# A change to a kernel

A Trainium2 kernel in Tile. Each change is traced through the code before it is run; then its result is given, and at the end why.

## The inputs

From the reference program:

~~~python
D_MODEL = 2048
BATCH = 1
SEQ = 256
DEPTH = 1
CHUNK = 64
MEM_TOKENS = 256
NORM_EPS = 1e-6
GDN_HEAD_DIM = 128
GDN_WIDTH = D_MODEL // 2
GDN_HEADS = GDN_WIDTH // GDN_HEAD_DIM
GDN_CONV = 4
GDN_COLS = 4 * GDN_WIDTH + 2 * GDN_HEADS
RWKV_HEAD_DIM = 64
RWKV_WIDTH = D_MODEL - GDN_WIDTH
RWKV_HEADS = RWKV_WIDTH // RWKV_HEAD_DIM
RWKV_DECAY_RANK = 64
RWKV_AAA_RANK = 64
RWKV_GATE_RANK = 160
RWKV_GN_EPS = 64e-5
RWKV_COLS = 3 * RWKV_WIDTH + RWKV_DECAY_RANK + RWKV_AAA_RANK + RWKV_GATE_RANK
IN_PROJ_COLS = GDN_COLS + RWKV_COLS
XA_HEADS = 4
XA_HEAD_DIM = D_MODEL // XA_HEADS
D_FF = 4 * D_MODEL
HEAD_DIM = 64
MIX_WIDTH = D_MODEL
N_HEADS_A = (MIX_WIDTH // 2) // HEAD_DIM
N_HEADS_B = (MIX_WIDTH // 2) // HEAD_DIM
WIDTH_A = N_HEADS_A * HEAD_DIM
WIDTH_B = N_HEADS_B * HEAD_DIM
IN_WIDTH = 4 * WIDTH_A + 4 * WIDTH_B
DILATED_CONFIGS = ((128, 1), (512, 4), (2048, 16))
NUM_BUCKETS = 32
T5_MAX_DISTANCE = 1024
GRID_W = 64
NA_ROWS = 8
NA_COLS = 16
LN_EPS = 1e-5
def setup_inputs(seed=0):
    out = dict(first_inputs(seed))
    for name, value in second_inputs(seed + 1).items():
        if name != "x":
            out[name + "_2"] = value
    return out
def setup_inputs(seed=0):
    import zlib
    import numpy as np
    out = dict(_drawn_inputs(seed))
    spreads = {}
    factors = {'norm_mix': 2.908,
     'gdn_norm_w': 7.2,
     'rwkv_w2': 8.0,
     'rwkv_a0': 3.337,
     'rwkv_k_k': 24.762,
     'rwkv_k_a': 7.113,
     'rwkv_ln_w': 8.0,
     'rwkv_ln_b': 29.225,
     'norm_xattn': 8.0,
     'norm_mem': 8.0,
     'norm_mlp': 3.443,
     'norm_final': 2.847,
     't5_bias_2': 7.823,
     'na_rpb_2': 5.115,
     'ln_bias_2': 2.842}
    for name, (base, spread) in spreads.items():
        noise = np.random.default_rng([zlib.crc32(name.encode()), seed]).standard_normal(out[name].shape)
        drawn = base * np.exp(spread * noise) if base else spread * noise
        out[name] = __import__('jax').numpy.asarray(drawn.astype(out[name].dtype))
    for name, factor in factors.items():
        out[name] = (out[name] * factor).astype(out[name].dtype)
    return out
~~~

## The kernel

This version passes the check below. Parts that the changes do not touch are left out, as marked.

~~~python
import math
from contextlib import ExitStack
import numpy as np
import concourse.bass as bass
import concourse.tile as tile
from concourse import mybir
F32 = mybir.dt.float32
F32R = mybir.dt.float32r
AF = mybir.ActivationFunctionType
ALU = mybir.AluOpType
AX = mybir.AxisListType
PSUM = bass.MemoryType.PSUM
DRAM = bass.MemoryType.DRAM
T = 256
D = 2048
ALPHA = 2.0 ** 0.25
C_DECAY = 0.5 * math.exp(-0.5)
K_ID, K_TRI, K_TRI2, K_BLK, K_ONE, K_SEL, K_MH, K_PH, K_X0, K_END = (
    0, 128, 256, 385, 513, 641, 643, 659, 675, 931)
def shape_constants():
    c = np.zeros((128, K_END), np.float32)
    t = np.arange(128)
    c[:, K_ID:K_ID + 128] = np.eye(128)
    c[:, K_TRI:K_TRI + 128] = t[:, None] <= t[None, :]
    c[:, K_TRI2:K_TRI2 + 129] = (t[:, None] < np.arange(129)[None, :]).astype(np.float32) - (t[:, None] < 64)
    c[:, K_BLK:K_BLK + 128] = (t[:, None] // 64) == (t[None, :] // 64)
    c[:, K_ONE:K_ONE + 128] = 1.0
    c[:, K_SEL:K_SEL + 2] = (t[:, None] // 64) == np.arange(2)[None, :]
    c[:, K_MH:K_MH + 16] = -0.5
    c[:, K_PH:K_PH + 16] = 0.5
# ... lines 31 to 36 left out
    start = np.clip(ci - 8, 0, 48)
    ok = (ci[None, :] >= start[:, None]) & (ci[None, :] < start[:, None] + 16)
    na = np.where(ok, 0.0, -1e30).astype(np.float32)
    nam = np.tile(na, (2, 4))
    rel = np.arange(-255, 256)
    n = np.abs(rel)
    large = 8 + (np.log(np.maximum(n, 1) / 8) / np.log(1024 / 8) * 8).astype(np.int64)
    large = np.minimum(large, 15)
    bucket = (rel > 0) * 16 + np.where(n < 8, n, large)
    cnt = (n <= 64).astype(int) + (n % 4 == 0) + (n % 16 == 0)
    hot = np.zeros((33, 512), np.float32)
    hot[bucket, np.arange(511)] = 1.0
    hot[32, :511] = np.where(cnt > 0, np.log(np.maximum(cnt, 1)), -1e30)
    return {"cst": c, "hot": hot, "nam": nam}
def block_kernel(tc, a, out, dbg=None, stop=99):
    nc = tc.nc
    ctx = ExitStack()
    dbg = dbg or {}
    def pool(name, space=None):
        kw = {"space": space} if space is not None else {"reuse_waits": "tile"}
        return ctx.enter_context(tc.tile_pool(name=name, bufs=1, **kw))
    def open_pool(name, side=None):
        cm = tc.tile_pool(name=name, bufs=1, side=side, reuse_waits="tile")
        return cm.__enter__(), lambda: cm.__exit__(None, None, None)
    fix = pool("fix")
    PS = {}
    def psum_phase(mm_bufs):
        if PS:
            PS["close"]()
        cm = tc.tile_pool(name="ps", bufs=1, space=PSUM, reuse_waits="tile")
        PS.update(pool=cm.__enter__(), close=lambda: cm.__exit__(None, None, None), mm=mm_bufs)
    psum_phase(3)
    dr = pool("dr", DRAM)
    def dump(name, ap):
        if name in dbg:
            nc.sync.dma_start(out=dbg[name], in_=ap)
    def mm(o, l, r, start=True, stop=True):
        nc.tensor.matmul(o, l, r, start=start, stop=stop)
    def act(o, i, f=AF.Copy, **kw):
        nc.scalar.activation(o, i, f, **kw)
    def tt(o, x, y, op, eng=None):
        (eng or nc.vector).tensor_tensor(out=o, in0=x, in1=y, op=op)
    def ts(o, x, s1, op0, s2=None, op1=None, eng=None):
        if op1 is None:
            (eng or nc.vector).tensor_scalar(out=o, in0=x, scalar1=s1, scalar2=None, op0=op0)
        else:
            (eng or nc.vector).tensor_scalar(out=o, in0=x, scalar1=s1, scalar2=s2, op0=op0, op1=op1)
    def stt(o, x, s, y, op0, op1):
        nc.vector.scalar_tensor_tensor(out=o, in0=x, scalar=s, in1=y, op0=op0, op1=op1)
    MUL, ADD, SUB, MAX, MIN = ALU.mult, ALU.add, ALU.subtract, ALU.max, ALU.min
    def pst(shape, name):
        return PS["pool"].tile(shape, F32, name=name, tag="ps", bufs=8 - PS["mm"])
    def mmt(shape, name):
        return PS["pool"].tile(shape, F32, name=name, tag="mm", bufs=PS["mm"])
    def pieces(src, tiles):
        with tc.high_priority():
            for q in range(4):
                nc.sync.dma_start(out=tiles[q], in_=src[0].rearrange("(t p) d -> p t d", p=128)[:, :, 512 * q:512 * q + 512])
        return lambda t, q: tiles[q][:, t, :]
    cst = fix.tile([128, K_END], F32, name="cst")
    nc.scalar.dma_start(out=cst[:, 0:128], in_=a["cst"][:, 0:128])
    xnp, close_xn = open_pool("xn")
    xq = pieces(a["x"], [xnp.tile([128, 2, 512], F32, name=f"xn{q}") for q in range(4)])
# ... lines 100 to 107 left out
    xinit = cst[:, K_X0:K_X0 + 256]
    def tr(o, i):
        n = i.shape[0]
        nc.tensor.transpose(o, i, ident[0:n, 0:n])
    def powc(o, i, e):
        nc.gpsimd.tensor_tensor(out=o, in0=i, in1=e, op=ALU.pow)
    def load_tok(src, dst):
        for t in range(2):
            for q in range(2):
                nc.sync.dma_start(out=dst[t][:, q * 1024:(q + 1) * 1024],
                                  in_=src[0, t * 128:(t + 1) * 128, q * 1024:(q + 1) * 1024])
    def rstd(src, name):
        ss = fix.tile([128, 2, 4], F32, name="ss", tag="ss", bufs=2)
        for q in range(4):
            for t in range(2):
                junk = fix.tile([128, 512], mybir.dt.bfloat16, name="junk", tag="junk", bufs=1)
                act(junk, src(t, q), AF.Square, accum_out=ss[:, t, q:q + 1])
        ms = fix.tile([128, 2], F32, name="ms", tag="ms", bufs=2)
        nc.vector.tensor_reduce(out=ms, in_=ss, axis=AX.X, op=ADD)
        ts(ms, ms, 1.0 / D, MUL, 1e-6, ADD)
        r = fix.tile([128, 2], F32, name=name)
        powc(r, ms, mhalf[:, 0:2])
        return r
    def row_bcast(r, where, name):
        p = pst([128, T], "rbp")
        for t in range(2):
            mm(p[:, t * 128:(t + 1) * 128], r[:, t:t + 1].to_broadcast([128, 128]), ident)
        o = where.tile([128, T], F32, name=name)
        act(o, p)
        return o
    def act_tiles(where=None, bufs=12):
        hs, ls = [], []
        for _ in range(4):
            h = (where or fix).tile([128, 4, T], F32R, name="ah", tag="act", bufs=bufs)
            l = (where or fix).tile([128, 4, T], F32R, name="al", tag="act", bufs=bufs)
            hs += [h[:, i, :] for i in range(4)]
            ls += [l[:, i, :] for i in range(4)]
        return hs, ls
    def split(src, h, l, scale=None):
        if scale is None:
            act(h, src)
            tt(l, src, h.bitcast(F32), SUB)
        else:
            act(h, src, scale=scale)
            stt(l, src, scale, h.bitcast(F32), MUL, SUB)
    def by_tok(h):
        return lambda t, q: h[t][:, q * 512:(q + 1) * 512]
    def transposed(src, gain, hs, ls, kts, new=None):
        for k in kts:
            p = (new or pst)([128, T], "tp")
            for t in range(2):
                tr(p[:, t * 128:(t + 1) * 128], src(t, k // 4)[:, (k % 4) * 128:(k % 4) * 128 + 128])
            split(p, hs[k], ls[k], gain[:, k:k + 1])
    pr1 = fix.tile([80, 128], F32, name="pr1")
    for i, n in enumerate(("norm_mix", "norm_mem", "norm_xattn", "norm_mlp", "norm_final")):
        src = a[n] if n == "norm_final" else a[n][0]
        nc.scalar.dma_start(out=pr1[16 * i:16 * i + 16, :], in_=src.rearrange("(r c) -> r c", c=128))
    pr2 = fix.tile([96, 128], F32, name="pr2")
    nc.scalar.dma_start(out=pr2, in_=a["gdn_conv_w"][0].rearrange("s (r c) -> (s r) c", c=128))
    pr3 = fix.tile([75, 128], F32, name="pr3")
    nc.gpsimd.memset(pr3, 0.0)
    nc.scalar.dma_start(out=pr3[0:26, :], in_=a["rwkv_mu"][0, 0:3328].rearrange("(r c) -> r c", c=128))
    nc.scalar.dma_start(out=pr3[26:27, 96:128], in_=a["rwkv_mu"][0:1, 3328:3360])
    for i, n in enumerate(("rwkv_k_k", "rwkv_k_a", "rwkv_r_k", "rwkv_ln_w", "rwkv_ln_b", "rwkv_a0")):
        src = a[n][0].rearrange("h c -> (h c)") if n == "rwkv_r_k" else a[n][0]
        nc.scalar.dma_start(out=pr3[27 + 8 * i:35 + 8 * i, :], in_=src.rearrange("(r c) -> r c", c=128))
    nc.scalar.dma_start(out=cst[:, 128:], in_=a["cst"][:, 128:])
    par = []
    for i, p in enumerate((pr1, pr2, pr3)):
# ... lines 177 to 179 left out
        o = fix.tile([128, n], F32, name=f"par{i}")
# ... lines 181 to 186 left out
    omu = fix.tile([128, 27], F32, name="omu")
    ts(omu, mu, -1.0, MUL, 1.0, ADD)
    ka2 = fix.tile([128, 8], F32, name="ka2")
    ts(ka2, p_ka, 0.5, MUL)
    ka1 = fix.tile([128, 8], F32, name="ka1")
    ts(ka1, p_ka, -0.5, MUL, 1.0, ADD)
    nkk2 = fix.tile([128, 8], F32, name="nkk2")
    ts(nkk2, p_kk, -0.5, MUL)
    a02 = fix.tile([128, 8], F32, name="a02")
    ts(a02, p_a0, 0.5, MUL)
    def bcast(name, src, n):
        t = fix.tile([128, n], F32, name=name)
        nc.scalar.dma_start(out=t, in_=src.partition_broadcast(128))
        return t
# ... lines 201 to 203 left out
    def piece(W, r0, nk, cols):
        n = sum(c[1] for c in cols)
        with tc.high_priority():
            raw = fix.tile([128, nk, n], F32, name="raw", tag="raw", bufs=3)
            for c0, m, d in cols:
                nc.sync.dma_start(out=raw[:, :, d:d + m],
                                  in_=W[r0:r0 + nk * 128, c0:c0 + m].rearrange("(k p) n -> p k n", p=128))
            hi = fix.tile([128, nk, n], F32R, name="whi", tag="whi", bufs=3)
            lo = fix.tile([128, nk, n], F32R, name="wlo", tag="wlo", bufs=3)
            act(hi, raw)
            tt(lo, raw, hi.bitcast(F32), SUB)
        return hi, lo
    def ws(W, cols, xh, xl, emit, kts=None, r0=0):
        n = sum(c[1] for c in cols) // 128
        acc = [mmt([128, 2, T], "acc") for _ in range((n + 1) // 2)]
        kts = kts or list(range(len(xh)))
        nk = 2
        for i in range(0, len(kts), nk):
            hi, lo = piece(W, r0 + kts[i] * 128, nk, cols)
            for c in range(n):
                o = acc[c // 2][:, c % 2, :]
                cc = slice(c * 128, c * 128 + 128)
                for j in range(nk):
                    k = kts[i + j]
                    mm(o, hi[:, j, cc], xh[k], start=(i + j == 0 and c % 2 == 0), stop=False)
                    mm(o, hi[:, j, cc], xl[k], start=False, stop=False)
                    mm(o, lo[:, j, cc], xh[k], start=False, stop=(i + j == len(kts) - 1 and (c % 2 == 1 or c == n - 1)))
        with tc.high_priority():
            for c in range(n):
                emit(c, acc[c // 2][:, c % 2, :])
    def as_(W, c0, xh, xl, emit, kts=None, r0=0):
        acc = [mmt([128, 512], "acc") for _ in range(2)]
        kts = kts or list(range(len(xh)))
        nk = 2
        for i in range(0, len(kts), nk):
            hi, lo = piece(W, r0 + kts[i] * 128, nk, [(c0, 512, 0)])
            for t in range(2):
                tk = slice(t * 128, t * 128 + 128)
                for j in range(nk):
                    k = kts[i + j]
                    mm(acc[t], xh[k][:, tk], hi[:, j, :], start=(i + j == 0), stop=False)
                    mm(acc[t], xh[k][:, tk], lo[:, j, :], start=False, stop=False)
                    mm(acc[t], xl[k][:, tk], hi[:, j, :], start=False, stop=(i + j == len(kts) - 1))
        with tc.high_priority():
            for t in range(2):
                emit(t, acc[t])
    xh, xl = act_tiles()
    mix = [fix.tile([128, 4, T], F32, name="mix", tag="act", bufs=12) for _ in range(4)]
    w_in = a["w_in"][0]
    O_R = 4112
    transposed(xq, gains["mix"], xh, xl, range(16))
    r0 = rstd(xq, "r0")
    rB0 = row_bcast(r0, fix, "rB0")
    close_xn()
    work_p, close_work = open_pool("work")
    def wk(shape, name, bufs=1, dt=F32):
        return work_p.tile(shape, dt, name=name, tag=name, bufs=bufs)
    rp, close_rk = open_pool("rwkv")
    def rk(shape, name, bufs=1, dt=F32):
        return rp.tile(shape, dt, name=name, tag=name, bufs=bufs)
    r0h = fix.tile([128, 2], F32, name="r0h")
    ts(r0h, r0, 0.5, MUL)
    def shifted(o, p, m, b0=0):
        n = p.shape[0]
        y = wk([128, T], "ey", bufs=2)[b0:b0 + n]
        tt(y, p, rB0[b0:b0 + n], MUL)
        act(o, y, scale=omu[b0:b0 + n, m:m + 1])
        stt(o[:, 1:T], y[:, 0:T - 1], mu[b0:b0 + n, m:m + 1], o[:, 1:T], MUL, ADD)
    thw = rk([128, T], "thw")
    sg2 = thw[96:128]
    wa = rk([128, T], "wa")
    sg1 = rk([128, T], "sg1")
    abT = wk([16, T], "tha")
    nc.gpsimd.memset(thw[64:65, :], 1.0)
    def emit_lora(c, p):
        if c == 0:
            shifted(wa, p, 24)
            act(thw[0:64, :], wa[0:64, :], AF.Tanh)
        elif c == 1:
            shifted(sg1, p, 25)
            act(sg1, sg1, AF.Tanh, scale=0.5)
            ts(sg1, sg1, 1.0, ADD)
        else:
            shifted(sg2, p[96:128, :], 26, 96)
            act(sg2, sg2, AF.Tanh, scale=0.5)
# ... lines 289 to 291 left out
    ab = fix.tile([128, 2, 16], F32, name="ab")
# ... lines 293 to 296 left out
    def small(name, shape=(128, 2, 8)):
        return fix.tile(list(shape), F32, name=name)
# ... lines 299 to 310 left out
    ts(s1, ax, 2.0, ADD)
    nc.vector.reciprocal(out=s1, in_=s1)
    tt(s1, s1, ax, MUL)
    tt(s2, s1, s1, MUL)
    ts(pl, s2, 1.0 / 17, MUL)
    for d in (15, 13, 11, 9, 7, 5, 3):
        stt(pl, pl, 1.0 / d, s2, ADD, MUL)
    stt(pl, pl, 1.0, s1, ADD, MUL)
    ts(xa, xa, 0.0, MAX)
    stt(pl, pl, 2.0, xa, MUL, ADD)
    g = small("g")
    for c in range(2):
        tt(g[:, c, :], pl[:, c, :], nea, MUL)
    gg, eg, neg_eg, tail = small("gg"), small("eg"), small("neg_eg"), small("tail", (128, 8))
    gp = pst([128, 3, 8], "gp")
    for c in range(2):
        mm(gp[:, c, :], tri, g[:, c, :])
    mm(gp[:, 2, :], ones, g[:, 0, :])
    nc.vector.tensor_copy(gg, gp[:, 0:2, :])
    act(eg, gg, AF.Exp)
    ts(neg_eg, eg, -1.0, MUL)
    tt(tail, gp[:, 2, :], gg[:, 0, :], SUB)
    act(tail, tail, AF.Exp)
    def inverse_blocks(nt):
        scr1 = dr.tile([8, 4, 32, 32], F32, name="scr1", tag="scr1", bufs=2)
        for b in range(4):
            nc.sync.dma_start(out=scr1[:, b].rearrange("p j i -> j p i"),
                                in_=nt[32 * b:32 * b + 32, :, 32 * b:32 * b + 32])
        nb = wk([128, 32, 32], "nb")
        for q in range(4):
            nc.sync.dma_start(out=nb[32 * q:32 * q + 32, :, :], in_=scr1.rearrange("p b j i -> (p b) j i"))
        X = wk([128, 8, 32], "X")
        tmp = wk([128, 8, 32], "Xt")
        nc.vector.tensor_copy(X, xinit.rearrange("p (u i) -> p u i", u=8))
        for k in range(31):
            n, m = 31 - k, k // 4 + 1
            tt(tmp[:, 0:m, 0:n], X[:, 0:m, k:k + 1].to_broadcast([128, m, n]),
               nb[:, k:k + 1, k + 1:32].to_broadcast([128, m, n]), MUL)
            tt(X[:, 0:m, k + 1:32], X[:, 0:m, k + 1:32], tmp[:, 0:m, 0:n], ADD)
        scr2 = dr.tile([32, 32, 32], F32, name="scr2", tag="scr2", bufs=2)
        for q in range(4):
            nc.sync.dma_start(out=scr2.rearrange("b (u q) i -> q b u i", q=4)[q], in_=X[32 * q:32 * q + 32, :, :])
        xt = wk([128, 8, 32], "xt")
        for b in range(4):
            nc.sync.dma_start(out=xt[32 * b:32 * b + 32, :, :],
                                in_=scr2.rearrange("(p b) c i -> b c p i", b=4)[b])
        return xt
    def inverse(nt, xt, tt_out):
        xd = wk([128, 8, 32], "Xt")
        nc.vector.transpose(out=xd, in_=xt)
        ty = wk([128, 8, 64], "ty")
        t64, y2 = ty[0:64], ty
        nc.gpsimd.memset(t64[0:32, :, 32:64], 0.0)
        nc.gpsimd.memset(tt_out, 0.0)
        for b in range(2):
            nc.gpsimd.tensor_copy(t64[32 * b:32 * b + 32, :, 32 * b:32 * b + 32], xd[32 * b:32 * b + 32, :, :])
        for b in range(4):
            nc.gpsimd.tensor_copy(tt_out[32 * b:32 * b + 32, :, 32 * b:32 * b + 32], xt[32 * b:32 * b + 32, :, :])
        py = pst([128, 8, 32], "py")
        y = wk([128, 8, 32], "X")
        for p in range(8):
            for q in range(2):
                e, o = slice(64 * q, 64 * q + 32), slice(64 * q + 32, 64 * q + 64)
                mm(py[o, p, :], nt[e, p, o], xd[e, p, :])
        for q in range(2):
            o = slice(64 * q + 32, 64 * q + 64)
            nc.vector.tensor_copy(y[o], py[o])
        pz = pst([128, 8, 32], "pz")
        for p in range(8):
            for q in range(2):
                e, o = slice(64 * q, 64 * q + 32), slice(64 * q + 32, 64 * q + 64)
                mm(pz[e, p, :], y[o, p, :], xt[o, p, :])
            mm(pz[32:64, p, :], xt[32:64, p, :], y[32:64, p, :])
        for q in range(2):
            e = slice(64 * q, 64 * q + 32)
            nc.vector.tensor_copy(tt_out[e, :, 64 * q + 32:64 * q + 64], pz[e])
        nc.vector.tensor_copy(t64[32:64, :, 0:32], pz[32:64])
        py2 = pst([128, 8, 64], "py2")
        for p in range(8):
            mm(py2[64:128, p, :], nt[0:64, p, 64:128], t64[:, p, :])
        nc.vector.tensor_copy(y2[64:128], py2[64:128])
        pz2 = pst([64, 8, 64], "pz2")
        for p in range(8):
            mm(pz2[:, p, :], y2[64:128, p, :], tt_out[64:128, p, 64:128])
        nc.vector.tensor_copy(tt_out[0:64, :, 64:128], pz2)
    rT, kT, vT = {}, {}, {}
    def emit_rkv(dst, name, m0):
        def f(c, p):
            t = rk([128, T], name, bufs=4)
            shifted(t, p, m0 + c)
            dst[m0 % 8 + c] = t
        return f
    def rwkv_quarter(qt):
        cts = (2 * qt, 2 * qt + 1)
        c0 = 256 * qt
        w2a = rk([128, 256], "w2a")
        nc.scalar.dma_start(out=w2a[0:64, :], in_=a["rwkv_w2"][0, :, c0:c0 + 256])
        nc.scalar.dma_start(out=w2a[64:65, :], in_=a["rwkv_w0"][:, c0:c0 + 256])
        a2t = rk([128, 256], "a2t")
        nc.scalar.dma_start(out=a2t[64:128, :], in_=a["rwkv_a2"][0, :, c0:c0 + 256])
        g2a = rk([128, 256], "g2a")
        nc.scalar.dma_start(out=g2a, in_=a["rwkv_g2"][0, 0:128, c0:c0 + 256])
        g2b = w2a[96:128]
# ... lines 414 to 420 left out
        AR = wk([128, 2, 2, 2, 128], "wA", bufs=2)
        BK = wk([128, 2, 2, 2, 128], "wB", bufs=2)
# ... lines 423 to 426 left out
        for i, ct in enumerate(cts):
            cc = slice(i * 128, i * 128 + 128)
            k, r, v = kT[ct], rT[ct], vT[ct]
            cp = pst([128, 2, 129], "cp")
            for c in range(2):
                mm(cp[:, c, :], wt[:, c, i * 128:(i + 1) * 128], tri2)
            P = wk([128, 2, 129], "P")
            Q = wk([128, 2, 129], "Q")
# ... lines 435 to 454 left out
            tt(AR[:, i, :, 1, :], v2(r), P[:, :, 1:129], MUL)
            stt(tha, tha, 1.0, k, ADD, MUL)
            stt(BK[:, i, :, 0, :], v2(tha), nkk2[:, ct:ct + 1], Q[:, :, 1:129], MUL, MUL)
            tt(BK[:, i, :, 1, :], v2(kp), Q[:, :, 1:129], MUL)
            stt(sq, r, p_rk[:, ct:ct + 1], kp, MUL, MUL)
            bp = pst([128, T], "bp")
            mm(bp, blk1, sq)
            tt(bon[:, i, :], bp, v, MUL)
        rn2 = wk([128, 2, 4], "rn2", bufs=2)
        ts(rn2, ssp, 1e-6, ADD)
        nc.vector.reciprocal(out=rn2, in_=rn2)
        nt = wk([128, 8, 128], "nt", bufs=2)
        for h1 in range(2):
            pn = pst([128, 2, 2, 128], "pn")
            e = slice(64 * h1, 64 * h1 + 64)
            for i in range(2):
                for c in range(2):
                    mm(pn[:, i, c, :], BK[e, i, c, 0, :], AR[e, i, c, 0, :])
            for i in range(2):
                for c in range(2):
                    h = 2 * i + h1
                    act(nt[:, c * 4 + h, :], pn[:, i, c, :], scale=rn2[:, c, h:h + 1])
        yield
        xt = inverse_blocks(nt)
        yield
        tinv = wk([128, 8, 128], "tinv")
        inverse(nt, xt, tinv)
        vtok = wk([128, 2, 4, 64], "p2d")
        vp = pst([128, 2, 256], "vp")
        for c in range(2):
            for i, ct in enumerate(cts):
                tr(vp[:, c, i * 128:(i + 1) * 128], vT[ct][:, c * 128:(c + 1) * 128])
        nc.vector.tensor_copy(vtok, vp.rearrange("p c (h n) -> p c h n", h=4))
        bk_tok = wk([128, 2, 4, 64], "p2e")
        btok, ktok = bk_tok[:, 0], bk_tok[:, 1]
        bkp = pst([128, 2, 256], "bkp")
        for w in range(2):
            for i in range(2):
                tr(bkp[:, w, i * 128:(i + 1) * 128], BK[:, i, 0, w, :])
        tt(btok, bkp[:, 0, :].rearrange("p (h n) -> p h n", h=4),
           rn2[:, 0, :].unsqueeze(2).to_broadcast([128, 4, 64]), MUL)
        act(ktok, bkp[:, 1, :].rearrange("p (h n) -> p h n", h=4))
        zs = wk([128, 2, 128], "zs")
        nc.gpsimd.memset(zs, 0.0)
        onp = pst([128, 2, 2, 128], "onp")
        for c in range(2):
            L = []
            for h in range(4):
                i, e = h // 2, slice(64 * (h % 2), 64 * (h % 2) + 64)
                lp = pst([128, 3, 128], "lp")
                mm(lp[:, 0, :], BK[e, i, c, 0, :], AR[e, i, c, 1, :])
                mm(lp[:, 1:3, :], BK[e, i, c, 1, :], AR[e, i, c, :, :])
                l = wk([128, 3, 128], "L", bufs=4)
                act(l[:, 0, :], lp[:, 0, :], scale=rn2[:, c, h:h + 1])
                act(l[:, 1:3, :], lp[:, 1:3, :])
                nc.gpsimd.affine_select(out=l[:, 0:3:2, :], in_=l[:, 0:3:2, :], pattern=[[0, 2], [1, 128]],
                                        compare_op=ALU.is_ge, fill=0.0, base=0, channel_multiplier=-1)
                nc.gpsimd.affine_select(out=l[:, 1, :], in_=l[:, 1, :], pattern=[[1, 128]],
                                        compare_op=ALU.is_ge, fill=0.0, base=-1, channel_multiplier=-1)
                L.append(l)
            rp_ = pst([128, 4, 64], "rp_")
            for h in range(4):
                if c == 1 and h % 2 == 0:
                    mm(rp_[:, h:h + 2, :], AR[:, h // 2, 1, 0, :], zs[:, h // 2, :], stop=False)
                mm(rp_[:, h, :], L[h][:, 1, :], vtok[:, c, h, :], start=(c == 0), stop=(c == 0 or h % 2 == 1))
            rs = wk([128, 4, 64], "rs")
            act(rs, rp_)
            up = pst([128, 4, 64], "up")
            for h in range(4):
                mm(up[:, h, :], tinv[:, c * 4 + h, :], rs[:, h, :])
            us = wk([128, 4, 64], "us")
            nc.vector.tensor_copy(us, up)
            op = pst([128, 4, 64], "op")
            for h in range(4):
                if c == 1 and h % 2 == 0:
                    mm(op[:, h:h + 2, :], AR[:, h // 2, 1, 1, :], zs[:, h // 2, :], stop=False)
                mm(op[:, h, :], L[h][:, 0, :], us[:, h, :], start=(c == 0), stop=False)
                mm(op[:, h, :], L[h][:, 2, :], vtok[:, c, h, :], start=False, stop=(c == 0 or h % 2 == 1))
            if c == 0:
                zp = pst([128, 2, 64], "zp")
                for h in range(4):
                    i, e = h // 2, slice(64 * (h % 2), 64 * (h % 2) + 64)
                    mm(zp[e, i, :], btok[:, h, :], us[:, h, :], stop=False)
                    mm(zp[e, i, :], ktok[:, h, :], vtok[:, 0, h, :], start=False)
                for h1 in range(2):
                    e = slice(64 * h1, 64 * h1 + 64)
                    tt(zs[e, :, e], zp[e], zsc[e].unsqueeze(2).to_broadcast([64, 2, 64]), MUL)
            mean = wk([128, 4], "mean", bufs=2)
            nc.vector.tensor_reduce(out=mean, in_=op, axis=AX.X, op=ADD)
# ... lines 544 to 561 left out
    gq, gk, gv = {}, {}, {}
# ... lines 563 to 579 left out
    def emit_z(h0):
        def f(t, p):
            z = wk([128, 4, 128], "z", bufs=2)
            zf = z.rearrange("p h n -> p (h n)")
            th = wk([128, 512], "zth")
            act(th, p, AF.Tanh, scale=r0h[:, t:t + 1])
            stt(zf, th, 1.0, p, ADD, MUL)
            tt(z, z, normw.unsqueeze(1).to_broadcast([128, 4, 128]), MUL, eng=nc.gpsimd)
            zs_[h0, t] = z
        return f
    def gdn_half(hf):
# ... lines 591 to 620 left out
        powc(hirk, nrm[:, :, 1, :], ph)
        ts(hirk, hirk, 0.5, MUL)
        powc(rqd, rq2, ph)
        tt(rqd, rqd, r0h.unsqueeze(2).to_broadcast([128, 2, 4]), MUL)
        cst_ = wk([128, 4], "cstail", bufs=2)
        tt(cst_, cs[:, 0, :], tail[:, h0:h0 + 4], MUL)
        nt = wk([128, 8, 128], "nt", bufs=2)
        at = wk([128, 8, 128], "wB", bufs=2)
        for c in range(2):
            cc = slice(c * 128, c * 128 + 128)
            for i in range(0, 4, 2):
                p = pst([128, 2, 2, 128], "gram")
                for j in range(2):
                    h = h0 + i + j
                    mm(p[:, j, 0, :], gk[h][:, cc], gk[h][:, cc])
                    mm(p[:, j, 1, :], gk[h][:, cc], gq[h][:, cc])
                for j in range(2):
                    q = c * 4 + i + j
                    stt(nt[:, q, :], p[:, j, 0, :], ncs[:, c, i + j:i + j + 1], gam[:, c, i + j, :], MUL, MUL)
                    stt(at[:, q, :], p[:, j, 1, :], cs[:, c, i + j:i + j + 1], gam[:, c, i + j, :], MUL, MUL)
            tt(at[:, 4 * c:4 * c + 4], at[:, 4 * c:4 * c + 4], tri.unsqueeze(1).to_broadcast([128, 4, 128]), MUL,
               eng=nc.gpsimd)
        yield
        xt = inverse_blocks(nt)
        yield
        tinv = wk([128, 8, 128], "tinv")
        inverse(nt, xt, tinv)
        vs = [wk([128, 4, 128], n) for n in ("p2a", "p2b")]
        for c in range(2):
            p = pst([128, 4, 128], "vsp")
            for i, h in enumerate(hs):
                tr(p[:, i, :], gv[h][:, c * 128:(c + 1) * 128])
            tt(vs[c], p, hirk[:, c, :].unsqueeze(2).to_broadcast([128, 4, 128]), MUL)
        ktl = wk([128, 4, 128], "p2c")
        p = pst([128, 4, 128], "ktp")
        for i, h in enumerate(hs):
            tr(p[:, i, :], gk[h][:, 0:128])
        tt(ktl, p, cst_.unsqueeze(2).to_broadcast([128, 4, 128]), MUL)
        S = wk([128, 4, 128], "p2d")
        for c in range(2):
            if c == 0:
                rhs = vs[0]
            else:
                p = pst([128, 4, 128], "ks")
                for i, h in enumerate(hs):
                    mm(p[:, i, :], gk[h][:, 128:256], S[:, i, :])
                rhs = vs[1]
                for i, h in enumerate(hs):
                    stt(rhs[:, i, :], p[:, i, :], neg_eg[:, 1, h:h + 1], rhs[:, i, :], MUL, ADD)
            p = pst([128, 4, 128], "ug")
            for i in range(4):
                mm(p[:, i, :], tinv[:, c * 4 + i, :], rhs[:, i, :])
            U = wk([128, 4, 128], "p2e")
            act(U, p)
            o = wk([128, 4, 128], "og")
            if c == 0:
# ... lines 677 to 679 left out
                nc.vector.tensor_copy(S, p)
            else:
                p = pst([128, 4, 128], "qs")
                for i, h in enumerate(hs):
# ... lines 684 to 688 left out
            if c == 0:
                nc.vector.tensor_copy(o, p)
            else:
                tt(o, p, o, ADD)
            sso = wk([128, 4], "sso", bufs=2)
# ... lines 694 to 699 left out
            tt(sso, sso, rqd[:, c, :], MUL)
            z = zs_[h0, c]
            for i in range(4):
                stt(o[:, i, :], o[:, i, :], sso[:, i:i + 1], z[:, i, :], MUL, MUL)
            p = pst([128, 4, 128], "ot")
            for i in range(4):
                tr(p[:, i, :], o[:, i, :])
            act(mix[hf][:, :, c * 128:c * 128 + 128], p)
    def chunks_g(hf):
        o = 512 * hf
        ws(w_in, [(1024 + o, 512, 0)], xh, xl, emit_conv(gk, "gk", 8 + 4 * hf))
        ws(w_in, [(o, 512, 0)], xh, xl, emit_conv(gq, "gq", 4 * hf))
        ws(w_in, [(2048 + o, 512, 0)], xh, xl, emit_conv(gv, "gv", 16 + 4 * hf))
        as_(w_in, 3072 + o, xh, xl, emit_z(4 * hf))
    def chunks_r(hf):
        o = O_R + 512 * hf
        ws(w_in, [(o + 1024, 512, 0)], xh, xl, emit_rkv(kT, "kT", 8 + 4 * hf))
        ws(w_in, [(o, 512, 0)], xh, xl, emit_rkv(rT, "rT", 4 * hf))
        ws(w_in, [(o + 2048, 512, 0)], xh, xl, emit_rkv(vT, "vT", 16 + 4 * hf))
    def step(u):
        next(u, None)
    g0, q0, q1, q2, q3, g1 = (gdn_half(0), rwkv_quarter(0), rwkv_quarter(1), rwkv_quarter(2), rwkv_quarter(3),
                              gdn_half(1))
    chunks_g(0)
    step(g0), step(g0)
    chunks_r(0)
    step(q0), step(g0), step(q0)
    step(q1), step(q0), step(q1)
    chunks_r(1)
    step(q2), step(q1), step(q2)
    step(q3), step(q2), step(q3)
    chunks_g(1)
    step(g1), step(q3), step(g1)
    close_rk()
    if stop <= 2:
        step(g1)
        for k in range(16):
            dump(f"mix{k}", mix[k // 4][:, k % 4, :])
        close_work()
        PS["close"]()
        ctx.close()
        return
    mq = pieces(a["mem"], [fix.tile([128, 2, 512], F32, name="raw", tag="raw", bufs=3) for _ in range(4)])
    mh, ml = act_tiles()
    with tc.high_priority():
        transposed(mq, gains["mem"], mh, ml, range(16), mmt)
        rm = rstd(mq, "rm")
    kmp, close_km = open_pool("kmem", "right")
    rBm = row_bcast(rm, kmp, "rBm")
    kmem = [kmp.tile([128, 4, T], F32, name=f"kmem{n}") for n in range(4)]
    for n in range(4):
        def emit_k(c, p, n=n):
            tt(kmem[n][:, c, :], p, rBm, MUL)
        ws(a["xattn_wk"][0], [(512 * n, 512, 0)], mh, ml, emit_k)
    step(g1)
    close_work()
    hp = pool("h")
    h = [hp.tile([128, D], F32, name=f"h{t}") for t in range(2)]
    load_tok(a["x"], h)
    vmp, close_vm = open_pool("vmem", "right")
    vmem = [vmp.tile([128, D], F32, name=f"vmem{t}") for t in range(2)]
    for n in range(4):
        def emit_v(t, p, n=n):
            act(vmem[t][:, 512 * n:512 * n + 512], p, scale=rm[:, t:t + 1])
        as_(a["xattn_wv"][0], 512 * n, mh, ml, emit_v)
    psum_phase(4)
    ap2, close_ap2 = open_pool("act2")
    mxh, mxl = act_tiles(ap2, 8)
    for i in (2, 3, 0, 1):
        for k in range(4):
            split(mix[i][:, k, :], mxh[4 * i + k], mxl[4 * i + k])
    hh, hl = act_tiles()
    def add_h(n):
        def f(t, p):
            s = slice(512 * n, 512 * n + 512)
            tt(h[t][:, s], p, h[t][:, s], ADD)
        return f
    for n in range(4):
# ... lines 778 to 790 left out
    scx = fix.tile([128, 2], F32, name="scx")
    ts(scx, rx, 512.0 ** -0.5, MUL)
    oh, ol = act_tiles(ap2, 8)
    t5 = xp.tile([33, 16], F32, name="t5")
    nc.gpsimd.memset(t5[32:33, :], 1.0)
    nc.scalar.dma_start(out=t5[0:32, :], in_=a["t5_bias_2"])
    hot = xp.tile([33, 512], F32, name="hot")
# ... lines 798 to 800 left out
    row = xp.tile([16, 512], F32, name="t5row")
    act(row, p)
    ta = dr.tile([16, 128 * 511 + 256], F32, name="ta")
    nr = xp.tile([112, 127], F32, name="narow")
    nc.gpsimd.memset(nr, 0.0)
    for hd in range(16):
        nc.gpsimd.dma_start(out=nr[7 * hd:7 * hd + 7, 48:79], in_=a["na_rpb_2"][0, hd, 4:11, :])
    LN_ = 7 * 127
    tn = dr.tile([16, 64 * LN_ + 512], F32, name="tn")
    def bias_rows(hd):
        nc.gpsimd.dma_start(out=ta[hd:hd + 1, 0:128 * 511].rearrange("h (r l) -> h r l", l=511),
                            in_=row[hd:hd + 1, 0:511].unsqueeze(1).to_broadcast([1, 128, 511]))
        nc.gpsimd.dma_start(out=tn[hd, 0:64 * LN_].rearrange("(r d l) -> d r l", d=7, l=127),
                            in_=nr[7 * hd:7 * hd + 7].unsqueeze(1).to_broadcast([7, 64, 127]))
    def xattn_head(n, qx):
# ... lines 816 to 820 left out
        mx = xp.tile([128, 2], F32, name="mx", tag="mx", bufs=2)
        nc.vector.tensor_reduce(out=mx, in_=sp, axis=AX.X, op=MAX)
        stt(mx, mx, -1.0, scx, MUL, MUL)
        e = xp.tile([128, 2, T], F32, name="xe", tag="xe", bufs=2)
        rs = xp.tile([128, 2], F32, name="xrs", tag="xrs", bufs=2)
# ... lines 826 to 829 left out
        for t in range(2):
            ts(e[:, t, :], e[:, t, :], rs[:, t:t + 1], MUL)
        tp = pst([128, 2, T], "xt")
        for t in range(2):
            for m in range(2):
                tr(tp[:, m, t * 128:(t + 1) * 128], e[:, t, m * 128:(m + 1) * 128])
        pT = xp.tile([128, 2, T], F32, name="xpT", tag="xpT", bufs=2)
# ... lines 837 to 842 left out
    for n in range(4):
        qx = [xp.tile([128, 2, T], F32, name="qx", tag="qx", bufs=4) for _ in range(2)]
        def emit_q(c, p, qx=qx):
            act(qx[c // 2][:, c % 2, :], p)
# ... lines 847 to 865 left out
    r2 = fix.tile([128, 2], F32, name="r2")
    tt(r2, rp2, rp2, MUL)
    mp, close_mlp = open_pool("mlp")
    accd = [mp.tile([128, D], F32, name=f"accd{t}") for t in range(2)]
    def mlp_up(b):
        uh, ul = [], []
        for q in range(4):
            u1 = mp.tile([128, 4, T], F32R, name="uh", tag="u", bufs=16)
            u2 = mp.tile([128, 4, T], F32R, name="ul", tag="u", bufs=16)
            def emit(c, p, u1=u1, u2=u2):
                r = mp.tile([128, T], F32, name="relu", tag="relu", bufs=2)
                act(r, p, AF.Relu)
                tt(r, p, r, MUL)
                split(r, u1[:, c, :], u2[:, c, :])
# ... lines 880 to 882 left out
        return uh, ul
    fh, fl = None, None
    def mlp_down(b, u):
        for n in range(4):
            s = slice(512 * n, 512 * n + 512)
            def emit(t, p, s=s):
                if b == 0:
                    act(accd[t][:, s], p)
                else:
                    tt(accd[t][:, s], p, accd[t][:, s], ADD)
                if b == 3:
                    stt(h[t][:, s], accd[t][:, s], r2[:, t:t + 1], h[t][:, s], MUL, ADD)
# ... lines 895 to 898 left out
    for b in range(4):
        nxt = mlp_up(b + 1) if b < 3 else None
        if b == 3:
            fh, fl = act_tiles()
# ... lines 903 to 907 left out
    def s2(shape, name, bufs=1, dt=F32):
        return sp2.tile(shape, dt, name=name, tag=name, bufs=bufs)
    yh, yl = act_tiles(sp2, 8)
    atp, close_at = open_pool("att")
    def at2(shape, name, bufs=1, dt=F32):
        return atp.tile(shape, dt, name=name, tag=name, bufs=bufs)
    rB = row_bcast(rf, sp2, "rB")
    rB8 = s2([128, T], "rB8")
    ts(rB8, rB, 0.125, MUL)
# ... lines 917 to 928 left out
    def bias_a(hd):
        b = at2([128, 2, T], "bias", bufs=3)
        for t in range(2):
            nc.sync.dma_start(out=b[:, t, :], in_=ta[hd, 255 - 128 * t:255 - 128 * t + 128 * 510]
                              .rearrange("(i l) -> i l", l=510)[:, 0:T])
        return b
    def bias_b(hd):
        b = at2([128, 2, T], "bias", bufs=3)
        for t in range(2):
            for q in range(2):
                ri = 2 * t + q
                off = (3 - ri) * 127 + 63
                src = tn[hd, off:off + 64 * (LN_ - 1)]
                nc.sync.dma_start(
                    out=b[64 * q:64 * q + 64, t, :].rearrange("p (r c) -> p r c", r=4),
                    in_=src.rearrange("(i l) -> i l", l=LN_ - 1)[:, 0:508].rearrange("i (r c) -> i r c", c=127)[:, :, 0:64])
        for t in range(2):
            tt(b[:, t, :], b[:, t, :], namask, ADD, eng=nc.gpsimd)
        return b
    namask = at2([128, T], "namask")
# ... lines 949 to 952 left out
    def emit_qk(name, sc):
        def f(c, p):
            t = at2([128, T], name, bufs=5)
            tt(t, p, sc, MUL)
            qk[name, c] = t
        return f
    def attention(grp, hf):
        for c in range(4):
            q, k = qk["q2", c], qk["k2", c]
            op = pst([128, T], "o2p")
            for e in range(2):
                hd = 8 * hf + 2 * c + e
                es = slice(64 * e, 64 * e + 64)
                b = bias_a(hd) if grp == 0 else bias_b(hd)
                sp = pst([128, 2, T], "s2p")
                for t in range(2):
# ... lines 969 to 986 left out
                act(pT, tp)
                vc = slice((2 * c + e) * 64, (2 * c + e) * 64 + 64)
                for m in range(2):
                    mm(op[es, :], qk["v2", m][:, vc], pT[:, m, :], start=(m == 0), stop=(m == 1))
# ... lines 991 to 993 left out
    for grp in range(2):
        g0 = 4096 * grp
        for hf in range(2):
            o = g0 + 512 * hf
            ws(w2, [(o, 512, 0)], fh, fl, emit_qk("q2", rB8))
            ws(w2, [(o + 1024, 512, 0)], fh, fl, emit_qk("k2", rB))
            def emit_v2(t, p):
                v = at2([128, 512], "v2", bufs=3)
                act(v, p, scale=rf[:, t:t + 1])
                qk["v2", t] = v
# ... lines 1004 to 1008 left out
            def emit_g(c, p, base=8 * grp + 4 * hf):
                gt = s2([128, T], "gt", bufs=2)
                tt(gt, p, rB, MUL)
                th = s2([128, T], "gth", bufs=2)
                act(th, gt, AF.Tanh, scale=0.5)
                stt(gt, th, 1.0, gt, ADD, MUL)
                tt(gt, gt, oall[base + c], MUL)
                split(gt, yh[base + c], yl[base + c])
            ws(w2, [(4096 * grp + 3072 + 512 * hf, 512, 0)], fh, fl, emit_g)
    lnp, close_ln = open_pool("ln")
    lng = lnp.tile([128, D], F32, name="lng")
    nc.scalar.dma_start(out=lng, in_=a["ln_gain_2"][0].partition_broadcast(128))
    lnb = lnp.tile([128, D], F32, name="lnb")
    nc.scalar.dma_start(out=lnb, in_=a["ln_bias_2"][0].partition_broadcast(128))
    st = [s2([128, 4, 6], f"st{t}") for t in range(2)]
    for n in range(4):
        def emit_o(t, p, n=n):
            s = slice(512 * n, 512 * n + 512)
            stt(h[t][:, s], h[t][:, s], ALPHA, p, MUL, ADD)
            nc.vector.bn_stats(out=st[t][:, n, :], in_=h[t][:, s])
        as_(a["w_out_2"][0], 512 * n, yh, yl, emit_o)
    for t in range(2):
# ... lines 1031 to 1037 left out
        for n in range(4):
            s = slice(512 * n, 512 * n + 512)
            act(h[t][:, s], h[t][:, s], AF.Identity, scale=rl, bias=nb_)
            tt(h[t][:, s], h[t][:, s], lng[:, s], MUL)
            tt(h[t][:, s], h[t][:, s], lnb[:, s], ADD, eng=nc.gpsimd if n % 2 == 0 else None)
            nc.sync.dma_start(out=out[0, t * 128:(t + 1) * 128, s], in_=h[t][:, s])
    close_ln()
    close_s2()
    PS["close"]()
    ctx.close()
_INS = ["x", "mem", "norm_mix", "w_in", "gdn_conv_w", "gdn_A_log", "gdn_dt_bias", "gdn_norm_w", "rwkv_mu", "rwkv_w0",
# ... lines 1049 to 1051 left out
def kernel(**inputs):
# ... lines 1053 to 1056 left out
    for name, v in [(n, inputs[n]) for n in _INS] + list(shape_constants().items()):
        v = np.ascontiguousarray(v)
        arrays[f"in_{name}_dram"] = v
        args[name] = nc.dram_tensor(f"in_{name}_dram", v.shape, mybir.dt.from_np(v.dtype), kind="ExternalInput").ap()
    out = nc.dram_tensor("out_0_dram", (1, T, D), F32, kind="ExternalOutput").ap()
    with tile.TileContext(nc, schedule_with_timeline_sim=True) as tc:
        block_kernel(tc, args, out)
    r = _run(nc, [arrays], core_ids=[0])
    return r.results[0]["out_0_dram"]
~~~

## The check

Each version is built for the chip and then run in the instruction-level simulator with its race detector on. The run must end, and the outputs must be finite and agree with the reference within bounds. A version can fail by a data race, a semaphore race, a deadlock, NaN or inf, wrong values, a read of memory that it has not written, or a refusal by the build. The simulator fills memory that was never written with NaN and refuses most reads of bytes that still belong to an earlier tile. Tile gives a tile its slot at its first write; tiles of one tag take their slots in the order in which the code first writes them, while other ready work may be reordered; a deadlock over slots is found when the kernel is built.

## Change 1, to the kernel above

~~~diff
--- before.py
+++ after.py
@@ -128,8 +128,8 @@
         r = fix.tile([128, 2], F32, name=name)
         powc(r, ms, mhalf[:, 0:2])
         return r
-    def row_bcast(r, where, name):
-        p = pst([128, T], "rbp")
+    def row_bcast(r, where, name, new=None):
+        p = (new or pst)([128, T], "rbp")
         for t in range(2):
             mm(p[:, t * 128:(t + 1) * 128], r[:, t:t + 1].to_broadcast([128, 128]), ident)
         o = where.tile([128, T], F32, name=name)
@@ -331,6 +331,12 @@
     ts(neg_eg, eg, -1.0, MUL)
     tt(tail, gp[:, 2, :], gg[:, 0, :], SUB)
     act(tail, tail, AF.Exp)
+    tinv = wk([128, 8, 128], "tinv")
+    ty = wk([128, 8, 64], "ty")
+    zs = rk([128, 2, 128], "zs")
+    nc.gpsimd.memset(tinv, 0.0)
+    nc.gpsimd.memset(ty[0:32, :, 32:64], 0.0)
+    nc.gpsimd.memset(zs, 0.0)
     def inverse_blocks(nt):
         scr1 = dr.tile([8, 4, 32, 32], F32, name="scr1", tag="scr1", bufs=2)
         for b in range(4):
@@ -347,27 +353,30 @@
             tt(tmp[:, 0:m, 0:n], X[:, 0:m, k:k + 1].to_broadcast([128, m, n]),
                nb[:, k:k + 1, k + 1:32].to_broadcast([128, m, n]), MUL)
             tt(X[:, 0:m, k + 1:32], X[:, 0:m, k + 1:32], tmp[:, 0:m, 0:n], ADD)
-        scr2 = dr.tile([32, 32, 32], F32, name="scr2", tag="scr2", bufs=2)
+        Y = wk([128, 8, 32], "Xt")
+        nc.vector.transpose(out=Y, in_=X)
+        xd = wk([128, 8, 32], "X")
         for q in range(4):
-            nc.sync.dma_start(out=scr2.rearrange("b (u q) i -> q b u i", q=4)[q], in_=X[32 * q:32 * q + 32, :, :])
+            for b in range(4):
+                o = xd[32 * b:32 * b + 32, :, q:32:4].rearrange("i p u -> i u p")
+                i_ = Y[32 * q:32 * q + 32, :, b:32:4]
+                if q == b:
+                    act(o, i_)
+                else:
+                    nc.vector.tensor_copy(o, i_)
+        return xd
+    def inverse(nt, xd):
         xt = wk([128, 8, 32], "xt")
+        nc.vector.transpose(out=xt, in_=xd)
+        t64, y2, tt_out = ty[0:64], ty, tinv
+        for b in range(2):
+            s = slice(32 * b, 32 * b + 32)
+            act(t64[s, :, s], xd[s])
         for b in range(4):
-            nc.sync.dma_start(out=xt[32 * b:32 * b + 32, :, :],
-                                in_=scr2.rearrange("(p b) c i -> b c p i", b=4)[b])
-        return xt
-    def inverse(nt, xt, tt_out):
-        xd = wk([128, 8, 32], "Xt")
-        nc.vector.transpose(out=xd, in_=xt)
-        ty = wk([128, 8, 64], "ty")
-        t64, y2 = ty[0:64], ty
-        nc.gpsimd.memset(t64[0:32, :, 32:64], 0.0)
-        nc.gpsimd.memset(tt_out, 0.0)
-        for b in range(2):
-            nc.gpsimd.tensor_copy(t64[32 * b:32 * b + 32, :, 32 * b:32 * b + 32], xd[32 * b:32 * b + 32, :, :])
-        for b in range(4):
-            nc.gpsimd.tensor_copy(tt_out[32 * b:32 * b + 32, :, 32 * b:32 * b + 32], xt[32 * b:32 * b + 32, :, :])
+            s = slice(32 * b, 32 * b + 32)
+            act(tinv[s, :, s], xt[s])
         py = pst([128, 8, 32], "py")
-        y = wk([128, 8, 32], "X")
+        y = wk([128, 8, 32], "Xt")
         for p in range(8):
             for q in range(2):
                 e, o = slice(64 * q, 64 * q + 32), slice(64 * q + 32, 64 * q + 64)
@@ -475,10 +484,9 @@
                     h = 2 * i + h1
                     act(nt[:, c * 4 + h, :], pn[:, i, c, :], scale=rn2[:, c, h:h + 1])
         yield
-        xt = inverse_blocks(nt)
+        xd = inverse_blocks(nt)
         yield
-        tinv = wk([128, 8, 128], "tinv")
-        inverse(nt, xt, tinv)
+        inverse(nt, xd)
         vtok = wk([128, 2, 4, 64], "p2d")
         vp = pst([128, 2, 256], "vp")
         for c in range(2):
@@ -494,8 +502,6 @@
         tt(btok, bkp[:, 0, :].rearrange("p (h n) -> p h n", h=4),
            rn2[:, 0, :].unsqueeze(2).to_broadcast([128, 4, 64]), MUL)
         act(ktok, bkp[:, 1, :].rearrange("p (h n) -> p h n", h=4))
-        zs = wk([128, 2, 128], "zs")
-        nc.gpsimd.memset(zs, 0.0)
         onp = pst([128, 2, 2, 128], "onp")
         for c in range(2):
             L = []
@@ -641,10 +647,9 @@
             tt(at[:, 4 * c:4 * c + 4], at[:, 4 * c:4 * c + 4], tri.unsqueeze(1).to_broadcast([128, 4, 128]), MUL,
                eng=nc.gpsimd)
         yield
-        xt = inverse_blocks(nt)
+        xd = inverse_blocks(nt)
         yield
-        tinv = wk([128, 8, 128], "tinv")
-        inverse(nt, xt, tinv)
+        inverse(nt, xd)
         vs = [wk([128, 4, 128], n) for n in ("p2a", "p2b")]
         for c in range(2):
             p = pst([128, 4, 128], "vsp")
@@ -720,13 +725,13 @@
         next(u, None)
     g0, q0, q1, q2, q3, g1 = (gdn_half(0), rwkv_quarter(0), rwkv_quarter(1), rwkv_quarter(2), rwkv_quarter(3),
                               gdn_half(1))
+    chunks_r(0)
+    step(q0), step(q0)
+    step(q1), step(q0), step(q1)
     chunks_g(0)
-    step(g0), step(g0)
-    chunks_r(0)
-    step(q0), step(g0), step(q0)
-    step(q1), step(q0), step(q1)
+    step(g0), step(q1), step(g0)
     chunks_r(1)
-    step(q2), step(q1), step(q2)
+    step(q2), step(g0), step(q2)
     step(q3), step(q2), step(q3)
     chunks_g(1)
     step(g1), step(q3), step(g1)
@@ -745,13 +750,15 @@
         transposed(mq, gains["mem"], mh, ml, range(16), mmt)
         rm = rstd(mq, "rm")
     kmp, close_km = open_pool("kmem", "right")
-    rBm = row_bcast(rm, kmp, "rBm")
+    with tc.high_priority():
+        rBm = row_bcast(rm, kmp, "rBm", mmt)
     kmem = [kmp.tile([128, 4, T], F32, name=f"kmem{n}") for n in range(4)]
     for n in range(4):
         def emit_k(c, p, n=n):
             tt(kmem[n][:, c, :], p, rBm, MUL)
         ws(a["xattn_wk"][0], [(512 * n, 512, 0)], mh, ml, emit_k)
-    step(g1)
+        if n == 0:
+            step(g1)
     close_work()
     hp = pool("h")
     h = [hp.tile([128, D], F32, name=f"h{t}") for t in range(2)]
~~~

### Trace

1. The hunks, in order.
 - `row_bcast` gains `new`; its PSUM tile `rbp` can come from tag "mm" instead of "ps".
 - After `act(tail, ...)`: `tinv` [128,8,128] and `ty` [128,8,64] are made once in the work pool, `zs` [128,2,128] once in the rwkv pool, each with one gpsimd memset.
 - `inverse_blocks`: `scr2` and its eight DMAs go. `Y` (tag "Xt") is a vector transpose of `X`, and `xd` (tag "X") is filled by 16 copies, four on ACT and twelve on DVE.
 - `inverse`: `xt` is now `transpose(xd)`, the diagonal copies move from gpsimd to ACT, both memsets go, and `y` moves from tag "X" to "Xt".
 - Callers in `rwkv_quarter` and `gdn_half`: `xd` is passed; the local `tinv` and `zs` go.
 - Unit order: chunks_r(0), q0, q1, then chunks_g(0), g0, and so on.
 - `rBm` is made at high priority with `mmt`; `step(g1)` runs after n == 0.

2. Index map of the old path. `nb` has partition 32q + 4p + b, and `scr2` is stored as "b (u q) i", so X[32q+4p+b, u, i] = M_pb[4u+q, i]. The old reload gave xt[32b+c, p, i] = M_pb[c, i], and the transpose gave xd[32b+i, p, c] = M_pb[c, i].

3. Index map of the new path. Y[32q+i, u, 4p+b] = X[32q+4p+b, u, i] = M_pb[4u+q, i]. The destination `xd[32*b:32*b+32, :, q:32:4].rearrange("i p u -> i u p")` at (i,u,p) is xd[32b+i, p, q+4u]. The source `Y[32*q:32*q+32, :, b:32:4]` at (i,u,p) is Y[32q+i, u, 4p+b].
 - Trip q=0, b=0, u=0, p=0: xd[i,0,0] = M_00[0,i]. Middle trip q=1, b=2, u=3, p=5: xd[64+i,5,13] takes Y[32+i,3,22] = M_52[13,i]. Last trip q=3, b=3, u=7, p=7: xd[96+i,7,31] takes Y[96+i,7,31] = M_77-slot (p=7, b=3), row 31.
 - All equal the old xd. Both views are [32,8,8], and slices 0:32:4 to 3:32:4 each give 8 columns, so xd is fully written. Then `xt = transpose(xd)` gives xt[32b+c,p,i] = M_pb[c,i], as before.

4. Are the copies legal operands? Each has one SBUF input and one SBUF output, both starting on a quadrant, with partitions in dim 0 and element steps after it. The input and output quadrants differ for q != b on DVE. The Trainium skill's Vector engine page models a hold when the output's start quadrant changes, and ties its hang to an instruction with two SBUF tensor inputs in different quadrants. A copy has one input, so it is no such instruction. The neighbouring `tt(X, X, tmp)` starts both inputs at partition 0.

5. Tags "X" and "Xt", bufs 1. Write order per unit is: X ("X"), tmp ("Xt"), Y ("Xt"), xd ("X"), y ("Xt"). Y takes tmp's slot after the k=30 addition read tmp. xd takes X's slot after the transpose read X. y takes Y's slot after the 16 copies. Could the next unit take X's slot before xd is consumed? The sequence of second and third steps is q0:2, q0:3, q1:2, q1:3, g0:2, g0:3, q2:2, q2:3, q3:2, q3:3, g1:2, g1:3. No second step falls between another unit's second and third, so xd is always released by instructions traced earlier.

6. Removed memset of `tt_out`: what keeps its zeros? Writes per unit are the four diagonal blocks, `tt_out[e, :, 64q+32:64q+64]` for rows 0:32 and 64:96, and `tt_out[0:64, :, 64:128]`. Nothing printed writes below the block diagonal: rows 32:64 cols 0:32, rows 96:128 cols 64:96, rows 64:128 cols 0:64. These stay 0 from `nc.gpsimd.memset(tinv, 0.0)`. `pz2` reads [64:128, 64:128]; its three upper blocks are rewritten before it and the fourth is the stable zero. The diagonal ACT writes against the previous unit's `mm(up..., tinv...)` are WAR within one tile, which Tile tracks and orders.

7. `ty`: zero at [0:32, :, 32:64]. `act(t64[s, :, s], xd[s])` fills rows 0:32 cols 0:32 and rows 32:64 cols 32:64; the pz copy fills rows 32:64 cols 0:32. None touches the zero block. `y2[64:128]` is fully copied from `py2` before `pz2` reads it. Every read byte has a writer.

8. `zs`: off-diagonal blocks must be zero. The only write is `tt(zs[e, :, e], zp[e], ...)`, rows e and cols e, in the c == 0 trip; reads are at c == 1. Each quarter rewrites both diagonal blocks first. It now lives in the rwkv pool: its last reader is q3's third step, traced before `close_rk()`. `tinv` and `ty` lie in work and g1's third step needs them after `close_rk()`; `close_work()` comes later. Space: 1 KiB moves from work to rwkv while both are open, so that total does not grow.

9. Unit order. How many units are live at once? First steps: q0, q1, g0, q2, q3, g1; each third step comes right after the next unit's first. Two are live at most, which matches bufs=2 of "nt" and "wB". Adjacent pairs are q-q, q-g, g-q, all pairs that already occurred (q0-q1, q3-g1, g0-q0), so bufs-1 tags in the unseen lines meet no new pairing. Each unit gets three steps.
 - kT, rT, vT have 4 buffers; chunks_r(1) writes keys 4..7 over 0..3, whose last readers are q0 and q1, both now fully traced earlier. chunks_g(1) follows g0's third step, which read gk, gv and the two `z` tiles. chunks_g(0) falls between q1's second step and g0's first, as chunks_g(1) does with q3 and g1. `emit_conv` and part of `gdn_half` are left out.

10. `rbp` in tag "mm": a wait cycle over three slots? Order is accs of chunks_g(1), 16 `tp` tiles, `rbp`, then accs of xattn_wk. `rbp` needs `rm`, which needs mq. The fourth mq piece waits for the first "raw" tile, read by kts 0..3 and the q=0 squares, both independent of `rbp`. Its drain into `rBm` may wait on rwkv memory, hence on q3's third step, which uses only "ps". No edge returns to "mm". Two matmuls with start=True on disjoint columns in one bank accumulate nothing across halves, so cleared bits do no harm.

11. `step(g1)` after n == 0: it uses "ps" tiles, work tiles and mix[1]; the later ws calls use "mm", raw, whi, wlo and kmem. The `if n == 0` body sits in the loop, so it runs once and before `close_work()`. Its `mix[1]` readers in `split(mix[i]...)` come later.

12. Waits that went with `scr2`: store-after-X and load-after-store. They are replaced by tracked SBUF dependences X to Y to xd to xt. ACT and DVE write interleaved columns of xd in one quadrant, at disjoint bytes, and the transpose depends on all 16 writers. The gpsimd copies replaced by ACT Copy stay fp32 to fp32.

13. Weighing: no fault was found. The riskiest new access is the read of stale-but-zero parts of `tinv`, closed by the write list in step 6; next is the 16-copy permutation, closed by step 3. Remaining doubt lies in the slot order among unseen lines after the reordering. The forecast is that the version passes.

Verdict before the run: it passes the check (chance of passing: 85 in 100).

### Result

The version passed the check.

## Why change 1 passed

A near version deadlocked:

~~~text
DeadlockException: Deadlock detected!
Tile gk_5367 (needed by I-5370, InstActivation from kernel.py::76) is waiting for a slot of tag 'gk' (without tag= or offset=, a tile's tag is its name) of pool 'work' (bufs=4); all of that tag's slots are held by gk_3910, gk_3920, gk_3930, gk_3940.
Tile ey_5388 (needed by I-5389, InstTensorTensor from kernel.py::78) is waiting for a slot of tag 'ey' (without tag= or offset=, a tile's tag is its name) of pool 'work' (bufs=2); all of that tag's slots are held by ey_5368, ey_5378.
[cut]
~~~

From that version to this one:

~~~diff
--- before.py
+++ after.py
@@ -729,11 +729,11 @@
     step(q0), step(q0)
     step(q1), step(q0), step(q1)
+    chunks_g(0)
+    step(g0), step(q1), step(g0)
     chunks_r(1)
-    step(q2), step(q1), step(q2)
+    step(q2), step(g0), step(q2)
     step(q3), step(q2), step(q3)
-    chunks_g(0)
-    step(g0), step(q3), step(g0)
     chunks_g(1)
-    step(g1), step(g0), step(g1)
+    step(g1), step(q3), step(g1)
     close_rk()
     if stop <= 2:
~~~

The place that could most easily break is the slot order of tag 'gk', which the message gives as bufs=4. One half of gdn fills all four, and the third step of g0 still reads them: `mm(p[:, i, :], gk[h][:, 128:256], S[:, i, :])`.

The passing order traces that step in `step(q2), step(g0), step(q2)`, before `chunks_g(1)`, so the second half's gk tiles wait only on earlier-traced readers.

The near version traced `chunks_g(0)`, `step(g0), step(q3), step(g0)`, `chunks_g(1)`, and only then `step(g1), step(g0), step(g1)`. There gk_5367 waits on gk_3910 to gk_3940, with ey tiles stuck behind it. The held tiles' reader, g0's third step, is traced after g1's first step, which needs the new gk tiles. Likely the return edge is a shared tag such as "ps", where the third step's tiles must follow g1's `gram` tiles; the message is cut before naming it. The rule comes from the check's text and the message: tiles of one tag are first written in code order, and a slot cycle is found at build.

The kernel before the change was safe too: `step(q0), step(g0), step(q0)` preceded its `chunks_g(1)`. The near program was never built, so nothing of it reached a chip; the passing version on a chip is not run.

The trace in hindsight. The forecast was right. Step 9 decided it: "chunks_g(1) follows g0's third step, which read gk, gv" is exactly the ordering whose absence deadlocked the near version.

Step 9 has one false clause: "each third step comes right after the next unit's first". That holds for q0, q1, g0, q2 and q3, five of six; g1 has no next unit, and its third step runs inside the xattn_wk loop at `if n == 0`. At most two live units remains true. Step 3 mislabels one block: with p = 7 and b = 3 it is M_73, not "M_77"; the indices it gives are right.

Step 9 relied on left-out parts of `emit_conv` and `gdn_half`. Step 10's drain waiting on rwkv memory was a guess. The pass settles the doubt about slot order among unseen lines for this build.

To carry over. When work units that share a fixed-buffer tag are reordered, check that the last reader of each old set does not wait, through data or through the order of another shared tag, on work that needs the refill; tracing that reader before the code that refills the tag, and before any unit that needs the refill, is one way to ensure it.
